# A change to a kernel

A Trainium2 kernel in Tile. Each change is traced through the code before it is run; then its result is given, and at the end why.

## The inputs

From the reference program:

~~~python
D_MODEL = 1024
BATCH = 1
SEQ = 2048
DEPTH = 2
DEC_BATCH = 8
DEC_SEQ = 4
PAST_LEN = 2048
PAGE_SIZE = 128
N_EVEN = (DEPTH + 1) // 2
N_ODD = DEPTH // 2
A_HEADS = 4
A_HEAD_DIM = D_MODEL // 8
A_WIDTH = A_HEADS * A_HEAD_DIM
B_HEADS = 4
B_HEAD_DIM = D_MODEL // 8
B_WIDTH = B_HEADS * B_HEAD_DIM
C_HEADS = 4
C_KEY_WIDTH = D_MODEL // 2
C_VAL_WIDTH = D_MODEL
C_KEY_DIM = C_KEY_WIDTH // C_HEADS
C_VAL_DIM = C_VAL_WIDTH // C_HEADS
C_GATE_RANK = 16
GLA_GATE_NORMALIZER = 16.0
CHUNK = 64
Q_BLOCK = 128
EVEN_IN = 4 * A_WIDTH + 4 * B_WIDTH + B_HEADS
ODD_IN = 2 * C_KEY_WIDTH + 2 * C_VAL_WIDTH + C_GATE_RANK
EPS = 1e-6
kernel_name = 'hgrn2_fox_gla_hybrid_step'
_drawn_inputs = setup_inputs
def setup_inputs(seed: int = 0) -> dict:
    key = jax.random.key(seed)
    ks = jax.random.split(key, 24)
    n_pages = PAST_LEN // PAGE_SIZE
    n_used = DEC_BATCH * n_pages
    n_pool = n_used + (n_used + 3) // 4
    nrm = jax.random.normal
    page_table = jax.random.permutation(ks[0], n_pool)[:n_used].reshape(DEC_BATCH, n_pages).astype(jnp.int32)
    return {
        'x_prompt': nrm(ks[1], (BATCH, SEQ, D_MODEL), jnp.float32),
        'x_sample': nrm(ks[2], (DEC_BATCH, DEC_SEQ, D_MODEL), jnp.float32),
        'cache_fox_k': nrm(ks[3], (N_EVEN, n_pool, PAGE_SIZE, B_HEADS, B_HEAD_DIM), jnp.float32),
        'cache_fox_v': nrm(ks[4], (N_EVEN, n_pool, PAGE_SIZE, B_HEADS, B_HEAD_DIM), jnp.float32),
        'cache_fox_logf': jax.nn.log_sigmoid(8.0 + 0.5 * nrm(ks[5], (N_EVEN, n_pool, PAGE_SIZE, B_HEADS), jnp.float32)),
        'state_hgrn': 0.5 * nrm(ks[6], (N_EVEN, DEC_BATCH, A_HEADS, A_HEAD_DIM, A_HEAD_DIM), jnp.float32),
        'state_gla': nrm(ks[7], (N_ODD, DEC_BATCH, C_HEADS, C_KEY_DIM, C_VAL_DIM), jnp.float32),
        'page_table': page_table,
        'norm_even': 1.0 + 0.1 * nrm(ks[8], (N_EVEN, D_MODEL), jnp.float32),
        'w_in_even': nrm(ks[9], (N_EVEN, D_MODEL, EVEN_IN), jnp.float32) * D_MODEL ** -0.5,
        'b_fox_f': 4.0 + 0.5 * nrm(ks[10], (N_EVEN, B_HEADS), jnp.float32),
        'lb_logits': 0.5 * nrm(ks[11], (N_EVEN + 1, A_WIDTH), jnp.float32),
        'hgrn_gain': 1.0 + 0.1 * nrm(ks[12], (N_EVEN, A_WIDTH), jnp.float32),
        'w_out_even': nrm(ks[13], (N_EVEN, A_WIDTH + B_WIDTH, D_MODEL), jnp.float32) * (A_WIDTH + B_WIDTH) ** -0.5,
        'norm_odd': 1.0 + 0.1 * nrm(ks[14], (N_ODD, D_MODEL), jnp.float32),
        'w_in_odd': nrm(ks[15], (N_ODD, D_MODEL, ODD_IN), jnp.float32) * D_MODEL ** -0.5,
        'w_gla_gate': nrm(ks[16], (N_ODD, C_GATE_RANK, C_KEY_WIDTH), jnp.float32) * C_GATE_RANK ** -0.5,
        'b_gla_gate': 0.1 * nrm(ks[17], (N_ODD, C_KEY_WIDTH), jnp.float32),
        'gla_gain': 1.0 + 0.1 * nrm(ks[18], (N_ODD, C_VAL_WIDTH), jnp.float32),
        'w_out_odd': nrm(ks[19], (N_ODD, C_VAL_WIDTH, D_MODEL), jnp.float32) * C_VAL_WIDTH ** -0.5,
        'final_norm': 1.0 + 0.1 * nrm(ks[20], (D_MODEL,), jnp.float32),
    }
def setup_inputs(seed=0):
    import zlib
    import numpy as np
    out = dict(_drawn_inputs(seed))
    spreads = {}
    factors = {'cache_fox_k': 3.876, 'cache_fox_v': 3.029, 'cache_fox_logf': 59.444}
    for name, (base, spread) in spreads.items():
        noise = np.random.default_rng([zlib.crc32(name.encode()), seed]).standard_normal(out[name].shape)
        drawn = base * np.exp(spread * noise) if base else spread * noise
        out[name] = __import__('jax').numpy.asarray(drawn.astype(out[name].dtype))
    for name, factor in factors.items():
        out[name] = (out[name] * factor).astype(out[name].dtype)
    return out
~~~

## The kernel

This version passes the check below. Parts that the changes do not touch are left out, as marked.

~~~python
from contextlib import ExitStack
import concourse.bass as bass
import concourse.tile as tile
from concourse import mybir
from concourse._compat import with_exitstack
from concourse.masks import make_identity
F32 = mybir.dt.float32
F32R = mybir.dt.float32r
BF16 = mybir.dt.bfloat16
F16 = mybir.dt.float16
I32 = mybir.dt.int32
I8 = mybir.dt.int8
# ... lines 13 to 15 left out
DRAM = bass.MemoryType.DRAM
P = 128
D = 1024
KT = D // P
T = 2048
HALF = 1024
DB, DS = 8, 4
TS = DB * DS
NTOK = T + TS
NPG = 16
NH = 4
EPS = 1e-6
WU = 272
# ... lines 29 to 40 stand in the diff
VPOOL = 1
XO = ("kt", "y", "vp", "c4", "sg")
TAG1 = "o"
PRT = ("st", "o")
# ... lines 45 to 56 stand in the diff
FOX_S = 500000.0
FOX_P = 270000.0
LIN3_A = 40000.0
LIN_E = (20000.0, 15000.0)
LIN_O = (31000.0, 23000.0)
# ... lines 62 to 68 stand in the diff
LEVELS = (1, 2, 4, 8, 16, 32, 64)
# ... lines 70 to 108 left out
class Kern:
# ... lines 110 to 113 left out
    def consts(self):
# ... lines 115 to 130 left out
        dp = self.ctx.enter_context(self.tc.tile_pool(name="scr", bufs=1, space=DRAM))
        self.qd = dp.tile([NH, P, 2, T], F16, name="qd")
        self.kd, self.vd = ([dp.tile([HALF, NH, 2, P], F16, name=f"{x}d{hf}") for hf in range(2)] for x in "kv")
        self.qs = dp.tile([NH, P, TS], F32, name="qs")
        self.ks = dp.tile([NH, P, TS], F32, name="ks")
        self.vs = dp.tile([TS, 512], F32, name="vs")
        self.sgd = dp.tile([NH, P, NTOK], F32, name="sgd")
        self.cbd = dp.tile([NH, T], F32, name="cbd")
# ... lines 139 to 145 stand in the diff
        self.g_odd = col("g_odd", i["norm_odd"][0], KT)
# ... lines 147 to 221 left out
    def gain_scale(self, g, pps, tag, nm):
        out = self.kcol(2)
        self.power2(self.spread(g, pps, tag, nm), 2.0**8, out)
        self.nc.vector.tensor_scalar(g, g, out[:, 0:1], None, ALU.mult)
        return out
# ... lines 227 to 234 left out
        ps = pps.tile([P, 512], F32, tag=tag, name=f"spr_{nm}")
# ... lines 236 to 245 left out
        ps = pps.tile([P, 512], F32, tag="pj", name=f"spr_{nm}")
        nc.tensor.matmul(ps[:, :P], m.to_broadcast([P, P]), self.ident, start=True, stop=True)
        t = pool.tile([P, 1], F32, tag="pow", name=f"pow_{nm}")
# ... lines 249 to 274 left out
    def half_unit(self, pool, pps, w, cols, key, nm, undo=None, k=1.0, also=(), raw=("wr", WU), scaler=None, keep=None):
        nc = self.nc
        width = sum(n for _, n in cols)
# ... lines 278 to 321 left out
    def later_unit(self, pool, pps, w, cols, key, undo=None):
        nc = self.nc
        h, width, t = KT // WSPLIT, sum(n for _, n in cols), {}
        def fetch():
            t["raw"] = pool.tile([P, WSPLIT, h, WU], F32, tag="lr", name=f"lr_{key}")
            for a, off, n, src in self.sources(w, cols, h):
                with nc.allow_non_contiguous_dma(reason="a few columns"):
                    nc.sync.dma_start(t["raw"][:, a, :, off : off + n], src)
        def parts():
            t["m"] = pool.tile([P, WSPLIT + 1], F32, tag="rm", name=f"rm_{key}")
            return [t["raw"][:, a, :, :width] for a in range(WSPLIT)]
        return (fetch,) + self.unit_scale(key, parts, lambda: t["m"], pool, pps, key, undo, 1.0)
# ... lines 334 to 355 left out
        t = pool.tile(shape, F32, tag="rs_t", name=f"rst_{nm}")
        nc.vector.tensor_scalar(t, ss, 1.0 / n, EPS, ALU.mult, ALU.add)
        r = pool.tile(shape, F32, tag="rs_r", name=f"rsr_{nm}")
        nc.gpsimd.tensor_tensor(r, t, self.mhalf[: shape[0]].to_broadcast(shape), ALU.pow)
        return r
    def norm_groups(self, pool, pps, act, hf, get_tile, gain, tags=("gr", "o")):
# ... lines 362 to 370 left out
                    sq = pool.tile([P, D], BF16, tag="th", name=f"nsq{c0}")
# ... lines 372 to 386 left out
                    t = pool.tile([P, KT, n], F32, tag="th", name=f"ng{c0}")
# ... lines 388 to 423 left out
                    sq = pool.tile([P, D], BF16, tag="th", name=f"nsq{c0}")
# ... lines 425 to 437 left out
            def turn():
                if grp[-1][0] == HALF:
                    self.sam = None
                for (c0, n), t in zip(grp, hl):
                    nc.sync.dma_start_transpose(act.both[:, :, :, c0 : c0 + n].rearrange("p x k t -> p (x k) t"),
                                                t.rearrange("p x d -> p (x d)"))
# ... lines 444 to 462 left out
            sq = pool.tile([P, D], BF16, tag="th", name=f"nsq{c0}")
# ... lines 464 to 481 left out
    def norm_fetch(self, act, hf, beside=iter(())):
        if hf == 0:
            self.sam = None
        for j, (c0, n) in enumerate(self.few_first(self.ttiles(hf))):
# ... lines 486 to 490 left out
        drain(beside)
# ... lines 492 to 512 left out
    def mm3(self, ps, lh, rh, first, last):
        nc = self.nc
        nc.tensor.matmul(ps, lh[0], rh[0], start=first, stop=False)
        nc.tensor.matmul(ps, lh[0], rh[1], start=False, stop=False)
        return nc.tensor.matmul(ps, lh[1], rh[0], start=False, stop=last)
    def proj_fm(self, pps, act, W, off, M, hf, evac, nm):
# ... lines 519 to 526 stand in the diff
        tl = self.ttiles(hf)
        per = 2 if width == 256 and pairs else 1
        for g in range(0, len(tl), per):
            grp = tl[g : g + per]
            n = grp[0][1]
            if n < P:
                evac(self.few_rows(pps, act, W, grp[0][0], nm, width), g, 1, n)
                yield 700
                continue
            ps = pps.tile([P, per, width], F32, tag=banks[self.bank % len(banks)], name=f"pt_{nm}{g}")
# ... lines 537 to 544 stand in the diff
        nc = self.nc
        if self.sam is None:
            self.sam = self.few.tile([P, KT, 2, TS], act[0].dtype, tag="sam", name=f"sam_{nm}")
            for j, x in enumerate(act):
                self.last_v = nc.vector.tensor_copy(self.sam[:, :, j], as32(x[:, :, c0 : c0 + TS]))
        ps = pps.tile([P, width], F32, tag="pj", name=f"pS_{nm}")
# ... lines 551 to 555 left out
        t = self.few.tile([P, 512], F32, tag="c2", name=f"few_{nm}")[:TS, :width].unsqueeze(1)
# ... lines 557 to 560 left out
    def silu2(self, wp, dst, ps, n, nm, c):
        nc = self.nc
        th = wp.tile([P, 512], F32, tag="th", name=f"th_{nm}")
        nc.scalar.activation(dst, ps, AF.Copy, scale=c)
        self.last_th = nc.scalar.activation(th[:, :n], dst, AF.Tanh, scale=0.5)
        self.last_dve = self.last_si = nc.vector.scalar_tensor_tensor(dst, th[:, :n], 1.0, dst, ALU.add, ALU.mult)
    def lin_attn(self, wp, pps, hf, h, dv, q, f, k, v, vs, sg, gain, S, s0, s_out, p_out, ydst, nm):
# ... lines 568 to 570 left out
        sc, scs, dg = self.scT[h % 2], self.scTs[h % 2], self.dg
        ps = pps.tile([P, 8, 32], F32, tag="gr", name=f"gd_{nm}")
# ... lines 573 to 579 left out
            ps = pps.tile([P, 4, P], F32, tag="gr", name=f"gds_{nm}")
# ... lines 581 to 588 left out
            ss = wp.tile([P, cpb], F32, tag="ss", name=f"ss_{nm}{g}")
            on = wp.tile([P, cpb, dv], F32, tag="c2", name=f"on_{nm}{g}")
# ... lines 591 to 597 left out
                    py = pps.tile([P, 512], F32, tag="gr", name=f"py_{nm}{g}{t}")
# ... lines 599 to 617 left out
                ps = pps.tile([P, 8, N], F32, tag="gr", name=f"gl_{nm}{w}")
# ... lines 619 to 640 left out
                    ps = pps.tile([P, 4, 64], F32, tag="gr", name=f"gls_{nm}{w}")
# ... lines 642 to 660 left out
            pk = pps.tile([P, 4, P], F32, tag="gr", name=f"ktS_{nm}")
# ... lines 662 to 678 left out
            kpad = [wp.tile([r3, 4, P], F32R if dv == 256 else F32, tag="kt", name=f"kpad_{nm}{j}") for j in range(2)]
# ... lines 680 to 701 left out
                    st = pps.tile([P, cpb, dv], F32, tag=("st", "gr")[x % 2], name=f"stS_{nm}{b0}")
# ... lines 703 to 723 left out
        def turn(g, cnt):
            pk = pps.tile([P, 4, P], F32, tag="gr", name=f"kt_{nm}{g}")
            for c in range(cnt):
                ch = cnt * g + c
                nc.tensor.transpose(pk[:, c], k[:, ch * P : (ch + 1) * P], self.ident)
            if split:
                return parts(pk[:, :cnt], "kt", f"k{g}", nc.vector)
            kt = wp.tile([P, 4, P], F32, tag="kt", name=f"kts_{nm}{g}")
            nc.scalar.activation(kt, pk, AF.Copy)
            return kt
# ... lines 734 to 741 left out
            st = pps.tile([P, cpb, dv], F32, tag="st", name=f"st_{nm}{g}")
# ... lines 743 to 787 left out
    def even_half(self, hf, act, wpool, wp, pps, npool, S):
# ... lines 789 to 794 left out
        def unit(cols, nm, run, k=1.0):
# ... lines 796 to 858 left out
                        t = wp.tile([P, 512], F32, tag="c2", name=f"B{which}{hf}{h}{c0}")
# ... lines 860 to 868 left out
                                t = wp.tile([P, 512], F32, tag="c2", name=f"BqS{h}")[:, :few]
# ... lines 870 to 876 left out
        def mk_bkv(hp, which):
            wide = which == "v" and hp == 0
            width = 260 if wide else 256
            def run(W):
# ... lines 881 to 884 left out
                def ev(ps, g, cnt, m):
# ... lines 886 to 891 left out
                        held[:] = [wp.tile([P, 2, 256], F32, tag="c2", name=f"B{which}{hf}{hp}{g}")]
                        if m == P:
                            held.append(wp.tile([P, 512], F32, tag="c2", name=f"B{which}s{hf}{hp}{g}").bitcast(
                                F16).rearrange("p (g h x d) -> p g h x d", g=2, h=2, x=2))
# ... lines 896 to 921 left out
                    if which == "k" and m < P:
                        pk = pps.tile([P, 2, 256], F32, tag="gr", name=f"BkT{hf}{hp}{g}")
                        for j in range(2):
                            nc.tensor.transpose(pk[:, j, :m], t[:m, 0, j * P : (j + 1) * P], self.ident[:m, :m])
                        ks = wp.tile([P, 2, 256], F32, tag="c2", name=f"BkS{hf}{hp}{g}")
# ... lines 927 to 929 left out
            cols = [({"k": 2560, "v": 3072}[which] + hp * 256, 256)] + ([(4096, 4)] if wide else [])
            U[f"B{which}{hp}"] = unit(cols, f"B{which}{hp}", run)
        for hp in range(2):
# ... lines 933 to 945 left out
    def phase_even(self):
        tc, nc, i = self.tc, self.nc, self.i
        def pool(name, **kw):
# ... lines 949 to 957 stand in the diff
            self.scales2, self.ready, self.fsc, self.logit, self.v_undo, self.cu = {}, {}, {}, {}, {}, {}
            self.sx_even = self.gain_scale(self.g_even, pps, "pj", "e")
            S1 = sp.tile([P, P], F32, name="Sx")
            S = [(sp.tile([P, P], F32, name=f"S{h}"), S1) for h in range(NH)]
            act = self.alloc_act(ap)
            self.few = wp
            last = iter(())
# ... lines 965 to 978 stand in the diff
                lins.append(lin)
            for hf in range(2):
                def get_x(c0, m, hf=hf):
                    t = wp.tile([P, HALF + TS], F32, tag="c4", name=f"nx{hf}_{c0}")[:, :D]
                    src = i["x_prompt"][0, hf * HALF + c0 : hf * HALF + c0 + m] if c0 < HALF else \
                        i["x_sample"].rearrange("b t d -> (b t) d")
# ... lines 985 to 991 stand in the diff
                    groups[0][0]()
                    for step in us[0][0]:
                        self.ready[0] = step()
# ... lines 995 to 1004 left out
                    steps = [lambda: None, lambda: behind(self.last_split, 1), lambda: None, lambda: None, groups[4][0]]
                    turns = [turn0, turn1] + [g[1] for g in groups[2:]]
# ... lines 1007 to 1011 left out
                    with tc.issue_after(self.last_x.ins), tc.issue_after(self.last_a.ins), \
                            tc.issue_after(self.last_si.ins):
# ... lines 1014 to 1022 stand in the diff
                        g[1]()
                    drain(last)
# ... lines 1025 to 1030 stand in the diff
                drain(mux(lin(2), LIN_E[hf], dense(9, 11), 2 * cost))
# ... lines 1032 to 1037 left out
                if hf == 0:
# ... lines 1039 to 1048 left out
                    ahead = [g[0] for g in nxt[:3]]
                else:
                    ahead = []
# ... lines 1052 to 1056 left out
                if hf == 1:
# ... lines 1058 to 1065 stand in the diff
        r = [(wo[0], [(u * 256, 256)], f"o0{u}", None) for u in range(4)]
        for h in range(NH):
            r += [(i["w_in_odd"][0], cols, key + str(h), self.sx_odd) for key, cols in self.odd_cols(h)]
        return r + [(wo[1], [(u * 256, 256)], f"o1{u}", None) for u in range(4)]
    @staticmethod
# ... lines 1071 to 1077 stand in the diff
                    if beside and n == 1 and u < 4:
                        st.enter_context(self.tc.issue_after(self.last_v.ins))
                    if self.last_ev is not None:
                        st.enter_context(self.tc.issue_after(self.last_ev.ins))
                    if n == 0 and self.last_turn is not None:
                        st.enter_context(self.tc.issue_after(self.last_turn.ins))
                    self.ready[u] = us[u][0][n]()
        for j in range(a, b):
            if j:
                todo = [[(j + 3, 0), (j + 2, 1)], [(j + 2, 2)], [(j + 2, 3)]]
            elif beside is None:
                todo = [[(2, 0), (1, 3)], [(3, 0)], [(2, 3)]]
            else:
                todo = [[(1, 0)], [(1, 1)], [(2, 0), (1, 2), (1, 3)], [(3, 0)]]
            if beside and j == 1:
                todo = [[(2, 1)], [(2, 2)], [(2, 3)], [(4, 0), (3, 1)], [(3, 2)], [(3, 3)]]
# ... lines 1094 to 1103 stand in the diff
                    step(*x)
# ... lines 1105 to 1109 left out
        nc.gpsimd.affine_select(ntri, ntri, [[1, P]], ALU.is_ge, 0.0, base=0, channel_multiplier=-1)
# ... lines 1111 to 1113 left out
        nc.gpsimd.affine_select(v, v, [[NPG, NH], [1, NPG]], ALU.is_gt, 0.0, base=0, channel_multiplier=-1)
# ... lines 1115 to 1117 left out
        ps = pps.tile([P, 512], F32, tag="gr", name="cum")
# ... lines 1119 to 1121 left out
        po = pps.tile([P, 512], F32, tag="gr", name="cumo")
        nc.tensor.matmul(po[:64, :1], mlow, rows[:, P - 1 : P], start=True, stop=True)
        for hp in range(2):
# ... lines 1125 to 1145 left out
    def phase_fox(self):
        tc, nc = self.tc, self.nc
        self.fox = ExitStack()
        f1, f0 = (self.fox.enter_context(tc.tile_pool(name=x, bufs=2, reuse_waits="tile")) for x in ("fe", "fx"))
        pp1, pp0 = (self.fox.enter_context(tc.tile_pool(name=x, bufs=2, space=PSUM, reuse_waits="tile"))
                    for x in ("fpa", "fpb"))
        if True:
# ... lines 1153 to 1158 left out
            with tc.tile_pool(name="fs", bufs=1, side="right", reuse_waits="tile") as s0:
                fs = Pool(s0, {"pg": PG, "kt": 2})
                self.prompt = self.fox_prompt(fx, pps, caus)
                drain(until(self.prompt, FOX_P, self.fox_sample(fs, pps), FOX_S))
    def fox_prompt(self, fx, pps, caus):
        nc = self.nc
        cbs, K, V, Q, SG = {}, {}, {}, {}, {}
        self.turns = []
        self.sample_done, self.last_exp, self.pks = False, None, []
        def bias(h, g):
            if g == 0:
                cbs[h] = fx.tile([P, T], F32, tag="cb", name=f"cb{h}")
            gs = slice(g * 512, (g + 1) * 512)
            nc.sync.dma_start(cbs[h][:, gs], self.cbd[h : h + 1, gs].to_broadcast([P, 512]))
# ... lines 1173 to 1186 left out
        def scores(h, G, b):
# ... lines 1188 to 1191 left out
            mx = fx.tile([P, 8], F32, tag="st1", name=f"mx{h}{tb}")
            L, na = [], 0
            q = [x[:, b * P : (b + 1) * P] for x in Q[h, G]]
            for j in range(G + 1):
                w = 512 if j < G else (b + 1) * P
                ps = pps.tile([P, 512], F32, tag="s", name=f"s{h}{tb}{j}")
                with ExitStack() as st:
                    if len(self.pks) > PKLAG:
                        st.enter_context(self.tc.issue_after(self.pks[-1 - PKLAG].ins))
                    self.last_pe = self.mm3(ps[:, :w], q, [x[:, :w] for x in K[h, j]], True, True)
                lt = fx.tile([P, 512], F32, tag="P", name=f"L{h}{tb}{j}")
                L.append((lt, w))
                parts = [(0, 512, cb[:, j * 512 : j * 512 + 512])] if j < G else \
                    ([(0, b * P, cb[:, j * 512 : j * 512 + b * P])] if b else []) + [(b * P, (b + 1) * P, cm)]
                for a, e, bs in parts:
                    init = -3e38 if na == 0 else mx[:, na - 1 : na]
# ... lines 1208 to 1225 left out
        def values(h, G, rows, po, b1, b2):
            ns, per = 4 * G + b2, 4 // (b2 - b1)
            c1, c2 = b1 * P, b2 * P
            alone = self.sample_done
            def turn(j):
                tag = "kt" if alone and j % 2 else "t"
                pt = pps.tile([P, 512], F32, tag=tag, name=f"pt{h}{G}{b1}{j}")
                w, parts = 0, []
                for s in range(j * per, min(j * per + per, ns)):
                    b0 = max(b1, s - 4 * G)
                    w = max(w, b0 * P if per == 1 else 0)
                    parts.append((s, w, b0 * P))
                    for b in range(b0, b2):
                        nc.tensor.transpose(pt[:, w : w + P], rows[b][s // 4][0][:, (s % 4) * P : (s % 4 + 1) * P],
                                            self.ident)
                        w += P
                th = fx.tile([P, 512], F16, tag="th", name=f"th{h}{G}{b1}{j}")
                tl = fx.tile([P, 512], F16, tag="tl", name=f"tl{h}{G}{b1}{j}")
                a = parts[0][1]
                self.turns.append((
                    nc.scalar.activation(th[:, a:w], pt[:, a:w], AF.Copy),
                    nc.vector.tensor_tensor(tl[:, a:w], pt[:, a:w], th[:, a:w], ALU.subtract)))
                return th, tl, parts
# ... lines 1249 to 1287 left out
    def strips(self, makers, sources):
        with self.tc.high_priority():
            first = makers[0]()
            for src in sources:
                self.tc.add_manual_dep(first.ins, src.ins.name, mybir.DependencyInfo(
                    mybir.DependencyClass.Sync, mybir.DependencyReason.DATA), reason="strips side by side")
            for m in makers[1:]:
                last = m()
        return last
    def page_regs(self, g, j):
        _, regs = self.nc.values_load_multi_w_load_instructions(
            self.tab[:, 4 * g : 4 * g + 4, j], (mybir.EngineType.SP,), min_val=0,
            max_val=self.i["cache_fox_k"].shape[1] - 1)
        return regs
    def page_load(self, t, cache, reg, x):
        src = self.i[cache][0, bass.ds(reg, 1)]
        if cache == "cache_fox_k":
            return self.nc.sync.dma_start(t[32 * x : 32 * x + 32], src.rearrange("o (k s) h d -> s (o k) (h d)", s=32))
# ... lines 1306 to 1334 stand in the diff
        def one(shape, name, dt=F32):
            return fs.tile(shape, dt, tag=name, name=name)
        asked = []
        def pages(cache, g, j):
            with ExitStack() as st:
                if len(asked) >= 8:
                    st.enter_context(self.tc.issue_after(asked[-8].ins))
                regs = self.page_regs(g, j)
            t = fs.tile([P, 4, 512], F32, tag="pg", name=f"pg{cache}{g}{j}")
            r = []
            for x in range(4):
                with ExitStack() as st:
                    if len(asked) < 8:
                        st.enter_context(self.tc.issue_after(first_v.ins))
# ... lines 1349 to 1364 stand in the diff
        vn = one([TS, 512], "vn")
        for t, d in ((qs, self.qs), (kn, self.ks), (sgs, self.sgd[:, :, T : T + TS])):
            nc.sync.dma_start(t, d.rearrange("h p t -> p h t"))
        nc.sync.dma_start(vn, self.vs)
        with self.tc.issue_after(self.last_l.ins):
            for which, t in (("q", qs), ("k", kn)):
# ... lines 1371 to 1402 stand in the diff
                lfp = fs.tile([P, 4, 512], F32, tag="pg", name="lfp")[:, 0].rearrange("p (s h) -> p s h", h=NH)
# ... lines 1404 to 1413 left out
                ntb = one([TS, DB, DS], "ntb")
# ... lines 1415 to 1417 left out
                mnew = one([P, DB, DS], "mnew")
                nc.gpsimd.memset(mnew, 0.0)
                for h in range(NH):
                    m = mnew[32 * h : 32 * h + 32]
                    nc.gpsimd.affine_select(m, m, [[-DS, DB], [-1, DS]], ALU.is_ge, NEG, base=0, channel_multiplier=1)
                    nc.gpsimd.affine_select(m, m, [[DS, DB], [0, DS]], ALU.is_ge, NEG, base=DS - 1, channel_multiplier=-1)
                zcol = one([P, 1], "zcol")
                nc.gpsimd.memset(zcol, 0.0)
                sel = one([P, NPG, DB, DS], "sel")
                nc.gpsimd.memset(sel, 1.0)
                nc.gpsimd.affine_select(sel, sel, [[-1, NPG], [-NPG, DB], [0, DS]], ALU.is_equal, 0.0,
                                        base=0, channel_multiplier=1)
            tots = one([P, NH], "tots")
            nc.vector.reduce_sum(tots, lfp.rearrange("p s h -> p h s"), axis=mybir.AxisListType.X)
            psf = pps.tile([P, NH, P], F32, tag="kt", name="psf")
            for h in range(NH):
                pt = pps.tile([P, 512], F32, tag="kt", name=f"lfT{h}")
                nc.tensor.transpose(pt[:, :P], lfp[:, :, h], self.ident)
                lt = one([P, P], "lfTs")
                nc.scalar.activation(lt, pt[:, :P], AF.Copy)
# ... lines 1438 to 1483 stand in the diff
            nc.tensor.matmul(sc[hs, :TS], qs[:, h], kn[:, h], start=True, stop=False, tile_position=(0, 32 * h))
            nc.tensor.matmul(sc[hs, :TS], self.lf[:TS, NPG, h : h + 1].to_broadcast([TS, TS]),
                             env["ntb"].rearrange("p b t -> p (b t)"), start=False, stop=True, tile_position=(0, 32 * h))
        nc.vector.tensor_tensor_reduce(pr[:, T:], sc[:, :TS], env["mnew"].rearrange("p b t -> p (b t)"), 1.0, mx[:, 3:4],
                                       ALU.add, ALU.max, mx[:, 4:5])
        nc.vector.tensor_scalar(mx[:, 5:6], mx[:, 4:5], -1.0, None, ALU.mult)
# ... lines 1490 to 1496 stand in the diff
            pt = pps.tile([P, 4, NH, DB, DS], F32, tag="kt", name=f"ppt{g}")
            for j in range(4):
                nc.tensor.transpose(pt[:, j].rearrange("p h b t -> p (h b t)"),
# ... lines 1500 to 1506 stand in the diff
        nc.vector.tensor_copy(pTn.rearrange("p b h t -> p h b t"), pt[:TS, 0])
        ys = one([P, NH, DB, DS], "ys")
        oS = fs.tile([P, 4, 512], F32, tag="kt", name="oS")[:, 0]
        nc.gpsimd.memset(oS, 0.0)
        for g in range(2):
            pv = pps.tile([P, 512], F32, tag="sc", name=f"pv{g}")
# ... lines 1513 to 1532 left out
            pt = pps.tile([P, NH, 4, 32], F32, tag="kt", name=f"oT{g}")
# ... lines 1534 to 1544 left out
        self.sample_done = True
# ... lines 1546 to 1564 left out
    def y_bounds(self, pps):
        nc = self.nc
        self.sy = [self.kcol(2) for _ in range(3)]
        self.hgrn_bound, f = self.kcol(), self.kcol()
        def most(out, keys):
            first, *rest = (self.scales[x][:, 2:3] for x in keys)
            nc.vector.tensor_scalar(out, first, 2.0**35, None, ALU.mult)
            for c in rest:
                nc.vector.scalar_tensor_tensor(out, c, 2.0**35, out, ALU.mult, ALU.max)
        b = self.hgrn_bound
        most(b, ("Ag0", "Ag1"))
        nc.vector.tensor_scalar(b, b, self.spread(self.g_hgrn, pps, "kt", "gh"), 128.0**0.5, ALU.mult, ALU.mult)
        most(f, ("Bg0", "Bg1"))
        nc.vector.tensor_scalar(f, f, self.spread(self.vmax[:, :NPG], pps, "kt", "vm"), 0.5, ALU.mult, ALU.mult)
        nc.vector.tensor_tensor(f, f, b, ALU.max)
        self.power2(f, 2.0**14, self.sy[0])
        g = self.kcol()
        most(g, [f"Cg{h}" for h in range(NH)])
        nc.vector.tensor_scalar(g, g, self.spread(self.g_gla, pps, "kt", "gg"), 16.0, ALU.mult, ALU.mult)
        self.power2(g, 2.0**14, self.sy[1])
    def y_pieces(self, hf, layer, act, pool, more=None):
# ... lines 1586 to 1611 left out
        for steps in self.y_pieces(hf, layer, act, pool):
# ... lines 1613 to 1620 left out
    def out_units(self, hf, layer, act, wpool, wp, pps, x2=None, done=None):
# ... lines 1622 to 1631 left out
                        t = wp.tile([P, 2, 256], F32, tag="c2", name=f"xo{layer}{hf}{u}{g}")
# ... lines 1633 to 1657 left out
    def odd_half(self, hf, act, wpool, wp, pps, S):
# ... lines 1659 to 1672 left out
        def mk_v(h):
            width = 272 if h == 0 else 256
            def run(W):
# ... lines 1676 to 1679 left out
                def ev(ps, g, cnt, m):
# ... lines 1681 to 1687 left out
                    if h == 0:
# ... lines 1689 to 1698 left out
                        if len(waiting) > 1:
                            waiting.pop(0)()
                        waiting.append(flip)
# ... lines 1702 to 1715 left out
                        ps = pps.tile([P, 512], F32, tag="pj", name=f"z{nm}{c0}")
# ... lines 1717 to 1749 left out
        us = []
# ... lines 1751 to 1758 left out
    def phase_odd(self):
        tc, nc, i, o = self.tc, self.nc, self.i, self.o
        def pool(name, **kw):
            return tc.tile_pool(name=name, bufs=1, reuse_waits="tile", **kw)
        with pool("act2", side="right") as ap, pool("w2", side="right") as w0, pool("yr2", side="right") as y0, \
# ... lines 1764 to 1770 left out
            S = []
# ... lines 1772 to 1774 left out
                sq = wp.tile([P, D], BF16, tag="th", name=f"fsq{hf}{c0}")
# ... lines 1776 to 1869 left out
                sq = wp.tile([P, D], BF16, tag="th", name=f"fsq1{j}{u}")
# ... lines 1871 to 1897 left out
class Pool:
    def __init__(self, pool, bufs, *others):
        self.pool, self.bufs, self.others = pool, bufs, others
    def tile(self, shape, dt, tag, name):
        for o in self.others:
            if tag in o.bufs:
                return o.tile(shape, dt, tag, name)
        if isinstance(self.bufs.get(tag), str):
            tag = self.bufs[tag]
        return self.pool.tile(shape, dt, tag=tag, name=name, bufs=self.bufs.get(tag))
# ... lines 1908 to 1921 left out
def kernel(**inputs):
# ... lines 1923 to 1926 left out
    arrays, ins, outs = {}, {}, {}
# ... lines 1928 to 1930 left out
        ins[name] = nc.dram_tensor(f"in_{name}", a.shape, mybir.dt.from_np(a.dtype), kind="ExternalInput").ap()
    for name, shape in OUT_SHAPES:
        outs[name] = nc.dram_tensor(f"out_{name}", shape, F32, kind="ExternalOutput").ap()
# ... lines 1934 to 1937 left out
~~~

## The check

Each version is built for the chip and then run in the instruction-level simulator with its race detector on. The run must end, and the outputs must be finite and agree with the reference within bounds. A version can fail by a data race, a semaphore race, a deadlock, NaN or inf, wrong values, a read of memory that it has not written, or a refusal by the build. The simulator fills memory that was never written with NaN and refuses most reads of bytes that still belong to an earlier tile. Tile gives a tile its slot at its first write; tiles of one tag take their slots in the order in which the code first writes them, while other ready work may be reordered; a deadlock over slots is found when the kernel is built.

## Change 1, to the kernel above

~~~diff
--- before.py
+++ after.py
@@ -29,12 +29,11 @@
 LAG_N = 2
 ASK = 0
 S0 = 12000.0
-SC_C = 1350.0
 Z_C = 4000.0
 OC4 = 6
 OC2 = 4
 EC2 = 4
-EWR = 3
+EWR = 4
 ETH = 2
 EY = 3
 OY = 2
@@ -45,12 +44,9 @@
 REST_P = 18000.0
 REST_S = 12200.0
 PG = 6
-AHEAD = (*range(4, 14), *range(19, 29))
-PRE = len(AHEAD)
-TURNED = [n for n in range(2 * 16) if (n + 1) * PRE // 32 > n * PRE // 32]
-PAST = 3
+KEYS = (*range(4 * 13, 4 * 18, 4), *range(4 * 18, 4 * 31, 2), 4 * 31)
+LATER = (*range(4, 14), *range(17, 27))
 VAHEAD = 3
-KAHEAD = 6
 PKLAG = 4
 NG = 2
 WSPLIT = 4
@@ -62,7 +58,7 @@
 LIN3_B = 27000.0
 YPOOL = (2, 6)
 DEC = 4500.0
-PV_C = 5860.0
+PV_C = 10080.0
 NEG = -1e30
 FAR = -3e38
 SCALE = 128.0 ** -0.5
@@ -139,7 +135,7 @@
         self.yT = [dp.tile([KT, P, NTOK], F32, name=f"yT{l}") for l in range(2)]
         self.x1d = dp.tile([NTOK, D], F32, name="x1d")
         self.xs = dp.tile([NTOK, 2 * D], F16, name="xs")
-        self.kT = dp.tile([PRE, P, 4 * 512], F32, name="kT")
+        self.scd = dp.tile([P, T], F32, name="scd")
         self.wd = dp.tile([16, P, 2 * KT * WU], F16, name="wd")
     def more_consts(self, mp):
         nc, i, cp, col = self.nc, self.i, self.cp, self.col
@@ -519,8 +515,8 @@
         for c0, n in self.segs(hf):
             ps = pps.tile([P, 512], F32, tag="pj", name=f"pf_{nm}{c0}")
             for k in range(KT):
-                self.mm3(ps[:M, :n], [x[:, k, off : off + M] for x in W],
-                         [x[:, k, c0 : c0 + n] for x in act], k == 0, k == KT - 1)
+                self.last_mm = self.mm3(ps[:M, :n], [x[:, k, off : off + M] for x in W],
+                                        [x[:, k, c0 : c0 + n] for x in act], k == 0, k == KT - 1)
             evac(ps[:M, :n], c0, n)
             yield 24 * (n / 2.4 + 3)
     def proj_tm(self, pps, act, W, hf, evac, nm, width=256, pairs=True, banks=("pj",)):
@@ -537,8 +533,8 @@
             self.bank += 1
             for j, (c0, n) in enumerate(grp):
                 for k in range(KT):
-                    self.mm3(ps[:n, j], [x[:, k, c0 : c0 + n] for x in act],
-                             [x[:, k, :width] for x in W], k == 0, k == KT - 1)
+                    self.last_mm = self.mm3(ps[:n, j], [x[:, k, c0 : c0 + n] for x in act],
+                                            [x[:, k, :width] for x in W], k == 0, k == KT - 1)
             evac(ps[:n, : len(grp)], g, len(grp), n)
             yield 24 * len(grp) * 110
     def few_rows(self, pps, act, W, c0, nm, width):
@@ -949,9 +945,9 @@
             return tc.tile_pool(name=name, bufs=1, reuse_waits="tile", **kw)
         with pool("act", side="right") as ap, pool("w", side="right") as w0, pool("wl", side="right") as wp1, \
                 pool("wk") as wp0, pool("nrm") as n0, pool("stt") as sp, pool("ps", space=PSUM) as pp0:
-            wpool = self.wpool = Pool(w0, {"w": 3, "wr": EWR, "rm": 2, "pow": 2, "lr": 2})
+            wpool = self.wpool = Pool(w0, {"w": 3, "wr": EWR, "rm": 3, "pow": 3, "lr": 1})
             wp = Pool(wp0, {"c4": 7, "sam": 1, "v4": 3, "sg": 3, "pd": 1, "kt": 2, "y": EY, "xpad": 1, "vs": 3,
-                            "ss": 2, "rs_t": 2, "rs_r": 2}, Pool(wp1, {"c2": EC2, "th": ETH}))
+                            "ss": 2, "rs_t": 2, "rs_r": 2, "qz": 1, "scs": 2}, Pool(wp1, {"c2": EC2, "th": ETH}))
             pps = Pool(pp0, {"pj": 3, "gr": 2, "st": 1, "o": 2})
             nrm = Pool(n0, {"th": 1, "nss": 4, "rs_t": 4, "rs_r": 4})
             self.early, self.last_ev, self.last_turn = set(), None, None
@@ -965,14 +961,13 @@
             order = ["v0", "g0", "qf0", "qf1", "Bq0", "Bg0", "v1", "g1", "qf2", "qf3", "Bq1", "Bg1",
                      "Bk0", "Bv0", "Bk1", "Bv1"]
             us, lins = [], []
-            def beside(x):
-                x -= 33
-                for n in (1, 2):
-                    if 0 <= x - 1 < len(self.later):
-                        self.later[x - 1][n]()
-                if 0 <= x < len(self.later):
-                    self.later[x][0]()
-            self.later, self.kept = [], {}
+            def beside(j, n):
+                if n == 0 and j - 1 in LATER:
+                    for step in self.later[LATER.index(j - 1)][1:]:
+                        step()
+                if n == 1 and j in LATER:
+                    self.later[LATER.index(j)][0]()
+            self.later, self.kept, self.kps, self.kts = [], {}, [], []
             for hf in range(2):
                 U, lin = self.even_half(hf, act, wpool, wp, pps, nrm, S)
                 us += [U[x] for x in order]
@@ -985,7 +980,7 @@
                     self.last_x = nc.sync.dma_start(t[:m], src)
                     return t
                 def dense(a, b, hf=hf):
-                    return self.staged(us, 16 * hf + a, 16 * hf + b, beside)
+                    return self.staged(us, 16 * hf + a, 16 * hf + b, beside, pps)
                 lin = lins[hf]
                 if hf == 0:
                     groups = self.norm_groups(nrm, pps, act, hf, get_x, self.g_even)
@@ -1014,9 +1009,6 @@
                         self.more_consts(wp)
                     drain(second)
                 else:
-                    self.sx_odd = self.gain_scale(self.g_odd, pps, "pj", "o")
-                    self.later = [self.later_unit(wpool, pps, w, cols, key, undo) for w, cols, key, undo in
-                                  self.later_units()]
                     first = dense(0, 1)
                     for g in nxt:
                         c = next(last, None)
@@ -1025,6 +1017,10 @@
                     drain(first)
                 cost = 20800.0
                 drain(dense(2 - hf, 3))
+                if hf == 0:
+                    self.sx_odd = self.gain_scale(self.g_odd, pps, "pj", "o")
+                    self.later = [self.later_unit(wpool, pps, w, cols, key, undo) for w, cols, key, undo in
+                                  self.later_units()]
                 drain(mux(lin(0), LIN_E[hf], dense(3, 5), 2 * cost))
                 drain(mux(lin(1), LIN_E[hf], dense(5, 8), 3 * cost))
                 drain(dense(8, 9))
@@ -1058,8 +1054,7 @@
                     self.bias_rows(pps, *masks)
                 last = dense(15, 16)
             drain(last)
-            for n in range(2):
-                self.ahead(wpool, 32, n)
+            self.ahead(wpool, pps, 4 * 32)
     def later_units(self):
         i = self.i
         wo = [i["w_out_even"][0], i["w_out_odd"][0]]
@@ -1071,7 +1066,7 @@
     def odd_cols(h):
         return (("Cv", [(1024 + h * 256, 256)] + ([(3072, 16)] if h == 0 else [])),
                 ("Cqk", [(h * P, P), (512 + h * P, P)]), ("Cg", [(2048 + h * 256, 256)]))
-    def staged(self, us, a, b, beside=None):
+    def staged(self, us, a, b, beside=None, pps=None):
         def step(u, n):
             if u < len(us) and (n or u not in self.early):
                 with ExitStack() as st:
@@ -1094,10 +1089,9 @@
             for n, c in enumerate(us[j][1](self.ready.pop(j))):
                 for x in todo.pop(0) if todo else ():
                     step(*x)
-                if beside:
-                    self.ahead(self.wpool, j, n)
-                    if n in (1, 3):
-                        beside(2 * j + n // 2)
+                if beside and n < 4:
+                    self.ahead(self.wpool, pps, 4 * j + n)
+                    beside(j, n)
                 yield c
             for t in todo:
                 for x in t:
@@ -1306,29 +1300,66 @@
         return self.nc.sync.dma_start(t[:, x], src.rearrange("o s h d -> (o s) (h d)"))
     def turn_block(self, kt, t, x):
         return self.nc.vector.transpose(kt[:, :, 32 * x : 32 * x + 32], t[:, x].rearrange("p (a e) -> p a e", e=32))
-    def ahead(self, pool, u, n):
-        nc = self.nc
-        m, old = (AHEAD.index(x) if x in AHEAD else None for x in (u, u - 1))
-        def turns(xs):
+    def queries(self, wp, s):
+        nc = self.nc
+        if s == 0:
+            self.q4 = wp.tile([P, 512], F32, tag="c2", name="q4").rearrange("p (x t) -> p x t", t=TS)
+            self.bm = wp.tile([P, 512], F32, tag="y", name="bm")[:, : 2 * TS].rearrange("p (g c) -> p g c", g=2)
+            self.qz = wp.tile([P, 2, NH * 4, TS], F32, tag="qz", name="qz")
+            for x in range(4):
+                r = slice(32 * x, 32 * x + 32)
+                nc.sync.dma_start(self.q4[r], self.qs.rearrange("h (a e) t -> e (h a) t", e=32))
+                m = self.bm[r].rearrange("p g (b t) -> p g b t", t=DS)
+                nc.gpsimd.memset(m, 1.0)
+                nc.gpsimd.affine_select(m, m, [[-4, 2], [1, DB], [0, DS]], ALU.is_equal, 0.0, base=-x,
+                                        channel_multiplier=0)
+            return
+        with self.tc.issue_after(self.last_dve.ins):
+            for hp in range(2):
+                x = slice(8 * hp, 8 * hp + 8)
+                for g in range(2):
+                    nc.vector.scalar_tensor_tensor(self.qz[:, g, x], self.q4[:, x], self.fsc["q", hp][1],
+                                                   self.bm[:, g : g + 1].to_broadcast([P, 8, TS]), ALU.mult, ALU.mult)
+    def ahead(self, pool, pps, t):
+        nc, wp = self.nc, self.few
+        if t in (4 * 12, 4 * 12 + 2):
+            self.queries(wp, t % 4)
+        def turns(x):
             with self.tc.issue_after(self.last_dve.ins):
-                for x in xs:
-                    self.turn_block(self.kt_ahead, self.kp_ahead, x)
-        if n == 0 and old is not None:
-            turns([3])
-        if n == 1 and old is not None:
-            nc.sync.dma_start(self.kT[old], self.kt_ahead.rearrange("p a s -> p (a s)"))
-        if m is None:
-            return
-        tag = "lr" if u < 16 else "wr"
-        if n == 1:
-            self.kp_ahead = pool.tile([P, 4, 512], F32, tag=tag, name=f"kp{m}")
+                self.made += [self.turn_block(self.kt_ahead, self.kp_ahead, y) for y in (x, x + 1)]
+        if t - 5 in KEYS and KEYS.index(t - 5) % 2:
+            j = KEYS.index(t - 5) // 2
+            nc.sync.dma_start(self.scd[:, j * P : (j + 1) * P], self.scs)
+        if t - 4 in KEYS:
+            j, g = divmod(KEYS.index(t - 4), 2)
+            ps = pps.tile([P, 512], F32, tag="gr", name=f"ks{j}{g}")[:, :P]
+            kt, made = self.kts.pop(0)
+            def score(x, h):
+                return lambda: nc.tensor.matmul(ps[32 * h : 32 * h + 32], self.qz[:, g, 4 * h + x], kt[:, 4 * h + x],
+                                                start=x == 0, stop=x == 3, tile_position=(0, 32 * h))
+            with self.tc.issue_after(self.last_mm.ins):
+                self.strips([score(x, h) for x in range(4) for h in range(NH)], made)
+            if g == 0:
+                self.scs = wp.tile([P, P], F32, tag="scs", name=f"scs{j}")
+                nc.scalar.activation(self.scs, ps, AF.Copy)
+            else:
+                nc.vector.tensor_tensor(self.scs, ps, self.scs, ALU.add)
+        if t - 3 in KEYS:
+            turns(2)
+            self.kts.append((self.kt_ahead, self.made))
+        if t - 2 in KEYS:
+            n = KEYS.index(t - 2)
+            self.kt_ahead, self.made = pool.tile([P, NH * 4, P], F32, tag="wr", name=f"kt{n}"), []
+            self.kp_ahead = self.kps.pop(0)
+            turns(0)
+        if t in KEYS:
+            n = KEYS.index(t)
+            kp = pool.tile([P, 4, 512], F32, tag="wr", name=f"kp{n}")
             with self.tc.issue_after(self.last_sp.ins):
-                regs = self.page_regs(TURNED[m] % 2, TURNED[m] // 2)
+                regs = self.page_regs(n % 2, n // 2)
                 for x in range(4):
-                    self.page_load(self.kp_ahead, "cache_fox_k", regs[x], x)
-        if n == 3:
-            self.kt_ahead = pool.tile([P, NH * 4, P], F32, tag=tag, name=f"kt{m}")
-            turns(range(3))
+                    self.page_load(kp, "cache_fox_k", regs[x], x)
+            self.kps.append(kp)
     def fox_sample(self, fs, pps):
         nc, i = self.nc, self.i
         fc = fs
@@ -1349,16 +1380,8 @@
                     r.append(self.page_load(t, cache, regs[x], x))
                 asked.append(r[-1])
             return t, r
-        def turned(n):
-            kt = fs.tile([P, NH * 4, P], F32, tag="pg", name=f"ktd{n}")
-            with ExitStack() as st:
-                if len(asked) < 8:
-                    st.enter_context(self.tc.issue_after(first_v.ins))
-                d = nc.sync.dma_start(kt.rearrange("p a s -> p (a s)"), self.kT[n])
-            asked.extend([d] * 4)
-            kts.append((kt, [d]))
         yield S0
-        marks, steps, first_v = [], [], self.last_vload
+        marks, first_v = [], self.last_vload
         qs = one([P, NH, TS], "qs")
         kn = one([P, NH, TS], "kn")
         sgs = one([P, NH, TS], "sgs")
@@ -1371,32 +1394,10 @@
                 for hp in range(2):
                     hs = slice(2 * hp, 2 * hp + 2)
                     nc.vector.tensor_scalar(t[:, hs], t[:, hs], self.fsc[which, hp][1], None, ALU.mult)
-        qz = one([P, 2, NH * 4, TS], "qz")
-        q4 = fs.tile([P, 2048], F32, tag="kt", name="q4")
-        bm = q4[:, 512:576].rearrange("p (g c) -> p g c", g=2)
-        q4 = q4[:, :512].rearrange("p (x t) -> p x t", t=TS)
-        for x in range(4):
-            r = slice(32 * x, 32 * x + 32)
-            nc.sync.dma_start(q4[r], self.qs.rearrange("h (a e) t -> e (h a) t", e=32))
-            m = bm[r].rearrange("p g (b t) -> p g b t", t=DS)
-            nc.gpsimd.memset(m, 1.0)
-            nc.gpsimd.affine_select(m, m, [[-4, 2], [1, DB], [0, DS]], ALU.is_equal, 0.0, base=-x, channel_multiplier=0)
-        with self.tc.issue_after(self.last_l.ins):
-            for hp in range(2):
-                x = slice(8 * hp, 8 * hp + 8)
-                for g in range(2):
-                    nc.vector.scalar_tensor_tensor(qz[:, g, x], q4[:, x], self.fsc["q", hp][1],
-                                                   bm[:, g : g + 1].to_broadcast([P, 8, TS]), ALU.mult, ALU.mult)
         pr = one([P, T + TS], "pr")
         mx = one([P, 8], "smx")
-        def turn(t, g, j):
-            kt = fs.tile([P, NH * 4, P], F32, tag="kt", name=f"kts{g}{j}")
-            for x in range(4):
-                steps.append(self.last_l)
-                with self.tc.issue_after(steps[max(0, len(steps) - KAHEAD)].ins):
-                    ins.append(self.turn_block(kt, t, x))
-                yield SC_C
-            kts.append((kt, ins[-4:]))
+        nc.sync.dma_start(pr[:, :T], self.scd)
+        yield 8000
         env = {}
         def past():
             with self.tc.issue_after(self.last_cm.ins):
@@ -1438,46 +1439,23 @@
                 nc.tensor.matmul(psf[:, h], lt, stri, start=True, stop=False)
                 nc.tensor.matmul(psf[:, h], mpg.rearrange("p b j -> p (b j)"), tots[:, h : h + 1].to_broadcast([P, P]),
                                  start=False, stop=True)
-                yield 600
+                yield 2000
             suf = one([P, NH, P], "suf")
             nc.vector.tensor_copy(suf, psf)
             env.update(suf=suf, sel=sel, mnew=mnew, ntb=ntb, zcol=zcol)
-        def score(h, g, j, x, kt, sc):
-            return lambda: nc.tensor.matmul(sc[32 * h : 32 * h + 32, j % 4 * P : (j % 4 + 1) * P], qz[:, g, 4 * h + x],
-                                            kt[:, 4 * h + x], start=(j % 4, g, x) == (0, 0, 0), stop=False,
-                                            tile_position=(0, 32 * h))
-        kts, ins = [], []
-        sc = None
-        for n in range(2 * NPG + 1):
-            if n < 2 * NPG:
-                j, g = n // 2, n % 2
-                if n in TURNED:
-                    turned(TURNED.index(n))
-                    yield 4 * SC_C
-                else:
-                    yield from turn(pages("cache_fox_k", g, j)[0], g, j)
-            if n == PAST:
-                yield from past()
-                self.y_bounds(pps)
-            if n == 0:
-                continue
-            j, g = (n - 1) // 2, (n - 1) % 2
-            c = j // 4
-            if (j % 4, g) == (0, 0):
-                sc = pps.tile([P, 512], F32, tag="sc", name=f"sc{c}")
-            kt, made = kts.pop(0)
-            self.pks.append(self.strips([score(h, g, j, x, kt, sc) for x in range(4) for h in range(NH)],
-                                        made))
-            if (j % 4, g) == (3, 1):
-                for jj in range(4):
-                    for h in range(NH):
-                        nc.tensor.matmul(sc[32 * h : 32 * h + 32, jj * P : (jj + 1) * P],
-                                         env["sel"][:, 4 * c + jj].rearrange("p b t -> p (b t)"), env["suf"][:, h],
-                                         start=False, stop=jj == 3, tile_position=(0, 32 * h))
-                nc.vector.tensor_tensor_reduce(pr[:, c * 512 : (c + 1) * 512], sc, env["zcol"].to_broadcast([P, 512]), 1.0,
-                                               -3e38 if c == 0 else mx[:, c - 1 : c], ALU.add, ALU.max,
-                                               mx[:, c : c + 1])
-                yield 1200
+        yield from past()
+        self.y_bounds(pps)
+        for c in range(4):
+            sc = pps.tile([P, 512], F32, tag="sc", name=f"sc{c}")
+            for jj in range(4):
+                for h in range(NH):
+                    nc.tensor.matmul(sc[32 * h : 32 * h + 32, jj * P : (jj + 1) * P],
+                                     env["sel"][:, 4 * c + jj].rearrange("p b t -> p (b t)"), env["suf"][:, h],
+                                     start=jj == 0, stop=jj == 3, tile_position=(0, 32 * h))
+            part = pr[:, c * 512 : (c + 1) * 512]
+            nc.vector.tensor_tensor_reduce(part, sc, part, 1.0, -3e38 if c == 0 else mx[:, c - 1 : c], ALU.add, ALU.max,
+                                           mx[:, c : c + 1])
+            yield 3000
         sc = pps.tile([P, 512], F32, tag="sc", name="scn")
         for h in range(NH):
             hs = slice(32 * h, 32 * h + 32)
@@ -1490,7 +1468,7 @@
         nc.scalar.activation(pr, pr, AF.Exp, bias=mx[:, 5:6], accum_out=mx[:, 6:7])
         nc.vector.reciprocal(mx[:, 7:8], mx[:, 6:7])
         nc.vector.tensor_scalar(pr, pr, mx[:, 7:8], 0.5, ALU.mult, ALU.mult)
-        yield 2000
+        yield 4000
         pT = fs.tile([P, 4, 512], F32, tag="kt", name="pT")
         pT = [pT[:, g].rearrange("p (j b h t) -> p j b h t", j=4, b=DB, h=NH) for g in range(4)]
         for g in range(4):
@@ -1500,7 +1478,7 @@
                                     pr[:, (4 * g + j) * P : (4 * g + j + 1) * P], self.ident)
             for j in range(4):
                 nc.vector.tensor_copy(pT[g][:, j].rearrange("p b h t -> p h b t"), pt[:, j])
-            yield 440
+            yield 2000
         pTn = one([TS, DB, NH, DS], "pTn")
         pt = pps.tile([P, 4, NH, DB, DS], F32, tag="kt", name="pptn")
         nc.tensor.transpose(pt[:TS, 0].rearrange("p h b t -> p (h b t)"), pr[:, T:], self.ident)
~~~

### Trace

1. Inventory, in diff order.
- Constants: `EWR` 3 to 4; `AHEAD`, `TURNED`, `PAST`, `KAHEAD`, `SC_C` go; `KEYS` and `LATER` come; `PV_C` is pacing.
- DRAM scratch: `kT` is replaced by `scd`, shape [P, T].
- `proj_fm`, `proj_tm`: each records `self.last_mm`.
- `phase_even` pools: `rm` 3, `pow` 3, `lr` 1, new tags `qz` 1 and `scs` 2.
- `beside(j, n)`: later units run by `LATER`; `kps` and `kts` lists are made.
- `dense` passes `pps`; `sx_odd` and `self.later` move to hf 0.
- The tail of `phase_even`: two `ahead` calls become one.
- `staged`: `ahead` gets `4 * j + n` for n below 4.
- `queries` is new and `ahead` is rewritten: the page keys are loaded, turned and scored here, with scores stored to `scd`.
- `fox_sample`: key loads, turns and scores go; `pr[:, :T]` is loaded from `scd`; `sel`/`suf` matmuls now make a group of their own; yields change.

2. `KEYS` by hand. `range(52, 72, 4)` gives 52, 56, 60, 64, 68, indices 0 to 4. `range(72, 124, 2)` gives 72 to 122, 26 values, indices 5 to 30. The last, 124, has index 31. That is 32 entries, one per (j, g) with 16 j and 2 g, so every page group has a slot.

3. `LATER` has 10 + 10 = 20 entries; `later_units` returns 4 + 12 + 4 = 20. The first is used at j = 4, n = 1. `self.later` is filled after `drain(dense(2 - hf, 3))` in hf 0 and before `dense(3, 5)`, so unit 4 finds it. For j below 4 no test in `beside` is met, because `n == 0` needs j - 1 in `LATER`, first true at j = 5. Index 19 fetches at j = 26 and finishes at j = 27. With `lr` at one buffer, each unit's remaining steps (j + 1, n = 0) precede the next fetch (n = 1). At the gap, 13 finishes at 14 and 17 starts fresh.

4. Are the queries ready? `queries(…, 0)` runs at t = 48 (unit 12) and `queries(…, 2)` at t = 50. `order` puts Bq0 at 4 and Bq1 at 10, both before 12, so the program order has the writers of `self.qs` and the `fsc["q", hp]` entries ahead of the readers. `q4` and `bm` are written on all four 32-row strips for x = 0 to 3. `qz` is written for both g and both halves of 16 slots, before the first score at t = 56.

5. First trip of the key pipeline. t = 52: `kp0` is made and four page loads issued. t = 54: `kt0` is made and `turns(0)` turns x = 0, 1. t = 55: `turns(2)` turns 2, 3 and appends `(kt_ahead, made)`. t = 56: score index 0, j = 0, g = 0, and `scs0` is written from PSUM; then `kp1` loads. t = 60: index 1, g = 1, adds into `scs`. t = 61: `t - 5` is 56, index 1, odd, so `scd[:, 0:128]` is stored. Within t = 61 nothing rebinds `self.scs` first.

6. Middle trip at spacing 2. At t = 74: `t - 4` = 70 is not in KEYS (68 then 72); `t - 2` = 72 makes `kt5`; 74 loads `kp6`. t = 76: score of 72 (index 5, g = 1), then `kt6`, then `kp7`. t = 77: `t - 5` = 72, index 5, odd, stores j = 2; `turns(2)` finishes `kt6`. t = 78 scores index 6 and makes a new `scs`. So each store at key + 5 precedes the rebinding at the next g = 0 score, key + 6. `kps` holds at most one entry, since `pop` at `t - 2` comes before the append at t.

7. `wr` slots at this spacing: `kt` n-2 until it is scored, `kt` n-1, `kp` n-1 and `kp` n make four, which is `EWR`. The scores that free `kt` n-2 are coded before the write of `kt` n-1. `half_unit` is mostly left out, so its holding span stays open; no cycle shows in the printed lines.

8. Score group: four strips `ps[32 * h : 32 * h + 32]`, `start=x == 0`. The PSUM page of the Trainium skill says a first matmul clears bits over its bank and the quadrants written; the four heads are in different quadrants, so no strip clears another. `gr` tiles are PSUM read by ScalarE and VectorE, and `nc.vector.tensor_tensor(self.scs, ps, self.scs, ALU.add)` has only one PSUM input.

9. Last trip. Key 122 (index 30, j = 15, g = 0): load t = 122, turns 124 and 125, score 126. Key 124 (index 31, j = 15, g = 1): load t = 124, `kt` at 126, `turns(2)` at 127, score at 128. `staged` reaches at most 4 * 31 + 3 = 127, because of `n < 4`. Then the tail calls `self.ahead(wpool, pps, 4 * 32)`, t = 128. There `t - 4` = 124 scores and adds into `scs15`. Does the store come? It needs `t - 5` = 124, that is t = 129. At t = 128 `t - 5` is 123, which is not in `KEYS`. The removed tail made two calls, n = 0 and 1; the new one makes one.

10. Is there another writer of `scd`? The name is new, so all uses stand in the diff: the allocation, the store in `ahead`, the load in `fox_sample`. The store for index 29 (key 120, j = 14) is at t = 125 and covers columns 1792 to 1919. Columns 1920 to 2047 have no writer. The finding holds on every schedule.

11. Reader: `nc.sync.dma_start(pr[:, :T], self.scd)` takes all 2048 columns. The 128 unwritten ones reach `part` for c = 3, are added to `sc`, go into the running maximum `mx[:, 3:4]`, then the exponent and the sum, so the decode output would be spoilt too.

12. Remaining places, briefly. The `sc` group in `fox_sample` starts at `start=jj == 0` on each quadrant, and later `jj` columns have clear bits and overwrite. `env` is filled by `past()` before its uses. `self.pks` stays empty, so `len(self.pks) > PKLAG` is false and nothing is indexed.

13. Weighing. Slot questions on `wr` and `gr` are possible only in lines not printed. The missing store is certain: the last page's scores stay in SBUF, and the load of `scd` would read 128 columns per partition that nothing wrote. The bytes are filled with NaN, so the same fault could be reported as NaN; the read itself comes first. The forecast is a failure by a read of never-written memory.

Verdict before the run: it reads memory that it has not written, or goes out of bounds (chance of passing: 4 in 100).

### Result

The version produced NaN or inf.

~~~text
NonfiniteError: scd_85 has 16384 nan elements, 6.25%
~~~

## Trying a fix

Step 9 found this fault. The message's 6.25% is 128 of the 2048 columns of `scd`, and 16384 is 128 partitions times 128 columns: block j = 15, whose store needs t = 129, while the tail stops at `4 * 32`. The repair has to supply that one further call.

~~~diff
--- before.py
+++ after.py
@@ -1055,5 +1055,6 @@
                 last = dense(15, 16)
             drain(last)
-            self.ahead(wpool, pps, 4 * 32)
+            for t in (4 * 32, 4 * 32 + 1):
+                self.ahead(wpool, pps, t)
     def later_units(self):
         i = self.i
~~~

At t = 129 only the test on `t - 5` is met: 124 is index 31, which is odd, so columns 1920 to 2047 of `scd` are stored from `scs15`. Nothing is loaded, turned or scored again, and no new tile is made. The whole of `scd` then has writers. The build already passed its slot search. The remaining risk is a fault in the sample's scores, or a race, that the NaN hid. Chance of passing: 85 in 100.

The patched version passed the check.

The run confirms that the two-call tail cures the fault: `scd` is complete, and the outputs agree with the reference within bounds. The patched version was not run on a chip. It gives up no overlap and no part of the change, since the added call issues only the missing store. No fault hid behind the NaN. The printed lines show no other drain that stops short.

## Why change 1 failed

The rule comes from the code: the calls to `ahead` must run to the last key plus the largest offset that it tests, the 5 of `if t - 5 in KEYS and KEYS.index(t - 5) % 2:`. Before the change the last entry of `AHEAD` was 28, and its store to `kT` came at u = 29, n = 1, inside the range that `staged` covers, so the tail had nothing left to store. A chip would be harmed too: by the code the last 128 columns would hold stale scratch in place of the scores of the last pair of page groups, j = 15.

The trace in hindsight. The forecast was right about the cause: step 9 decided it, and step 10 gave the unwritten columns. The recount of `KEYS` (32 entries, 5 + 26 + 1), `LATER` (20) and the pipeline ticks agrees.

One point in step 13 does not match: "the read itself comes first". The message names no read; it reports NaN elements in `scd`, the other form that the step allowed, so the verdict's form, a read of memory not written, was the wrong one of the two.

Step 7 left the holding span of weight tiles in `half_unit` open. The patched version keeps the printed `EWR` of 4 and builds, so no slot deadlock came of it. The run bears out steps 8 and 12, which found no fault in the score groups.

To carry over. When a software pipeline is driven by one tick counter, add to the last scheduled item the largest offset at which work for it is still due (here 5, since index 31 is odd) and check that the drain calls at the end reach that tick, especially when a two-call tail is rewritten as one.
